# A change to a kernel

A Trainium2 kernel in raw Bass. Each change is traced through the code before it is run; then its result is given, and at the end why.

## The inputs

From the reference program:

~~~python
D_MODEL = 2048
BATCH = 1
SEQ = 256
DEPTH = 2
N_A_LAYERS = DEPTH // 2
N_B_LAYERS = DEPTH - N_A_LAYERS
RWKV_HEAD = 64
RWKV_HEADS = D_MODEL // RWKV_HEAD
D_DECAY_LORA = max(32, int(round(1.8 * D_MODEL ** 0.5 / 32)) * 32)
D_AAA_LORA = max(32, int(round(1.8 * D_MODEL ** 0.5 / 32)) * 32)
D_GATE_LORA = max(32, int(round(0.6 * D_MODEL ** 0.8 / 32)) * 32)
GN_EPS = 64e-5
MOBA_HEAD_DIM = 128
MOBA_HEADS = D_MODEL // MOBA_HEAD_DIM
MOBA_BLOCK = 256
MOBA_TOPK = 3
MOBA_Q_CHUNK = 32
NEG = -1e30
D_FF = ((8 * D_MODEL // 3 + 255) // 256) * 256
ALPHA = (2 * DEPTH) ** 0.25
BETA = (8 * DEPTH) ** -0.25
LN_EPS = 1e-5
kernel_name = "yoco_rwkv7_moba_deepnorm"
_drawn_inputs = setup_inputs
def setup_inputs(seed: int = 0) -> dict:
    key = jax.random.key(seed)
    ks = iter(jax.random.split(key, 40))
    f32 = jnp.float32
    D, F, H, N = D_MODEL, D_FF, RWKV_HEADS, RWKV_HEAD
    A, Bn = N_A_LAYERS, N_B_LAYERS
    HD = MOBA_HEADS * MOBA_HEAD_DIM
    def dense(shape, fan_in, scale=1.0):
        return jax.random.normal(next(ks), shape, f32) * (scale * fan_in ** -0.5)
    def noise(shape, s):
        return jax.random.normal(next(ks), shape, f32) * s
    ratio = jnp.arange(D, dtype=f32) / (D - 1)
    w0_base = -6.0 + 5.0 * ratio ** 0.85 + 0.5
    return {
        "x": jax.random.normal(next(ks), (BATCH, SEQ, D), f32),
        "a_mix": jax.random.uniform(next(ks), (A, 6, D), f32, 0.1, 0.9),
        "a_w_r": dense((A, D, D), D),
        "a_w_k": dense((A, D, D), D),
        "a_w_v": dense((A, D, D), D),
        "a_w_o": dense((A, D, D), D, BETA),
        "a_w0": w0_base[None, :] + noise((A, D), 0.1),
        "a_w1": dense((A, D, D_DECAY_LORA), D, 0.1),
        "a_w2": dense((A, D_DECAY_LORA, D), D_DECAY_LORA, 0.1),
        "a_a0": noise((A, D), 0.1),
        "a_a1": dense((A, D, D_AAA_LORA), D, 0.1),
        "a_a2": dense((A, D_AAA_LORA, D), D_AAA_LORA, 0.1),
        "a_g1": dense((A, D, D_GATE_LORA), D),
        "a_g2": dense((A, D_GATE_LORA, D), D_GATE_LORA),
        "a_k_k": 0.85 + noise((A, D), 0.02),
        "a_k_a": 1.0 + noise((A, D), 0.02),
        "a_r_k": -0.04 + noise((A, H, N), 0.02),
        "a_lnx_w": 1.0 + noise((A, D), 0.02),
        "a_lnx_b": noise((A, D), 0.02),
        "kv_w_k": dense((D, HD), D),
        "kv_w_v": dense((D, HD), D),
        "b_w_q": dense((Bn, D, HD), D),
        "b_w_o": dense((Bn, HD, D), HD, BETA),
        "ffn_w_gate": dense((DEPTH, D, F), D),
        "ffn_w_up": dense((DEPTH, D, F), D),
        "ffn_w_down": dense((DEPTH, F, D), F, BETA),
        "ln1_w": 1.0 + noise((DEPTH, D), 0.02),
        "ln1_b": noise((DEPTH, D), 0.02),
        "ln2_w": 1.0 + noise((DEPTH, D), 0.02),
        "ln2_b": noise((DEPTH, D), 0.02),
    }
def setup_inputs(seed=0):
    import zlib
    import numpy as np
    out = dict(_drawn_inputs(seed))
    spreads = {}
    factors = {'a_w1': 8.0,
     'a_w2': 8.0,
     'a_a0': 5.771,
     'a_a1': 8.0,
     'a_a2': 8.0,
     'a_k_k': 8.0,
     'a_k_a': 8.0,
     'a_r_k': 7.811,
     'a_lnx_w': 8.0,
     'a_lnx_b': 8.0}
    for name, (base, spread) in spreads.items():
        noise = np.random.default_rng([zlib.crc32(name.encode()), seed]).standard_normal(out[name].shape)
        drawn = base * np.exp(spread * noise) if base else spread * noise
        out[name] = __import__('jax').numpy.asarray(drawn.astype(out[name].dtype))
    for name, factor in factors.items():
        out[name] = (out[name] * factor).astype(out[name].dtype)
    return out
~~~

## The kernel

This version passes the check below. Parts that the changes do not touch are left out, as marked.

~~~python
from contextlib import ExitStack
import numpy as np
import concourse.bass as bass
from concourse import mybir
F32 = mybir.dt.float32
F32R = mybir.dt.float32r
ALU = mybir.AluOpType
ACT = mybir.ActivationFunctionType
AX = mybir.AxisListType
P = 128
D = 2048
T = 256
TT = T // P
KT = D // P
NB = 512
NJ = D // NB
# ... lines 17 to 25 left out
HD = 64
CHUNK = 64
PAIRS = D // P
LEVELS = 6
HEADS = 16
DEPTH = 2
ALPHA = float((2 * DEPTH) ** 0.25)
LN_EPS = 1e-5
GN_EPS = 64e-5
NEG = -1e30
# ... lines 36 to 42 stand in the diff
    s, t = i[:, None], i[None, :]
    same = s // CHUNK == t // CHUNK
    c = np.zeros((P, C_END), np.float32)
    c[:, C_ID:C_ID + P] = s == t
# ... lines 47 to 58 stand in the diff
    c[:, C_CAP:C_CAP + P] = cap
    c[:, C_CAP + P:C_CAP + 2 * P] = 3e38
    c[:, C_CAP + 2 * P:C_CAP + 3 * P] = cap
    return c
# ... lines 63 to 71 left out
class Count:
    def __init__(self, sem):
        self.sem, self.base, self.n = sem, 0, 0
    def up(self, ins):
        ins.then_inc(self.sem, 1)
        self.n += 1
    def now(self, back=0):
        return self.base + (self.n - back)
    def enter(self, i, per):
        self.start, self.per = self.n, per
        self.base = i * per + self.start
        self.n = 0
    def leave(self, trips):
        assert self.n == self.per, (self.n, self.per)
        self.base, self.n = 0, self.start + trips * self.per
def trunk(nc, x, rows, rwkv_rows, lora, w, consts, ln_rows, y):
    with ExitStack() as ctx:
        def sem(name):
            return ctx.enter_context(nc.semaphore(name))
        def sb(name, shape, dt=F32, stack=ctx):
            return stack.enter_context(nc.sbuf_tensor(name, shape, dt))
# ... lines 93 to 95 left out
        ident = sb("ident", [P, P])
        mixT = sb("mixT", [P, 6 * KT])
        lnT = sb("lnT", [P, 2 * 2 * 2 * KT])
        stats = sb("stats", [P, TT, NJ, 6])
        mv = sb("mv", [P, TT, 2])
# ... lines 101 to 107 stand in the diff
        ahi = sb("ahi", [P, KT, T], F32R)
        alo = sb("alo", [P, KT, T], F32R)
        with ExitStack() as early:
            big = sb("big", [P, 124 * 256], stack=early)
        common = sb("common", [P, 36 * 256])
        hThi = sb("hThi", [P, FT, T], F32R)
        hTlo = sb("hTlo", [P, FT, T], F32R)
        ps = ctx.enter_context(nc.psum_tensor("ps", [P, 8, NB], F32))
        def carve(base, at, *shape):
            n = int(np.prod(shape))
            v = base[:, at:at + n]
            if len(shape) == 1:
                return v
            names = "abcd"[:len(shape)]
            return v.rearrange(f"p ({' '.join(names)}) -> p {' '.join(names)}", **{q: n for q, n in zip(names[:-1], shape[:-1])})
        KB = 256
        K_ = carve(big, 0, TT, D)
        L_ = carve(big, 16 * KB, TT, D)
# ... lines 126 to 129 left out
        R_ = carve(big, 40 * KB, TT, D)
        V_ = carve(big, 56 * KB, TT, D)
        A_ = carve(big, 72 * KB, TT, D)
# ... lines 133 to 135 left out
        rowsl = carve(big, 122 * KB, P)
        xn = K_
        w1 = carve(big, 56 * KB, KT, LR)
        a1 = carve(big, 62 * KB, KT, LR)
        g1 = carve(big, 40 * KB, KT, LG)
# ... lines 141 to 180 stand in the diff
        ntmp = carve(big, 36 * KB, TT, NB)
        H = carve(common, 0, TT, D)
        Zn = carve(common, 16 * KB, TT, D)
        ltmp = carve(common, 32 * KB, 2, KC, T)
        gtmp = carve(common, 32 * KB, TT, NB)
# ... lines 186 to 197 left out
        raw_landed = [sem(f"raw_landed{s}") for s in range(RING)]
        hi_done, split_done, chunk_used = sem("hi_done"), sem("split_done"), sem("chunk_used")
        bank_free = [sem("bank_free0"), sem("bank_free1")]
        x_in, rows_in, g1_in, wa1_in, wa2_in, id_in = (sem(n) for n in ("x_in", "rows_in", "g1_in", "wa1_in", "wa2_in", "id_in"))
        xt_made, xt_copied, xx_done, rows_made = (
            sem(n) for n in ("xt_made", "xt_copied", "xx_done", "rows_made"))
        lmix_done, lora1_made, lora1_copied, ones_set, lora2_made, lora2_copied = (
            sem(n) for n in ("lmix_done", "lora1_made", "lora1_copied", "ones_set", "lora2_made", "lora2_copied"))
# ... lines 206 to 214 stand in the diff
        z_tr, z_tr_done = sem("z_tr"), sem("z_tr_done")
        xhat_done, ln_tr, ln_aff, ln_hi, h_done = (sem(n) for n in ("xhat_done", "ln_tr", "ln_aff", "ln_hi", "h_done"))
        h_tr, hhi_done, hlo_done = (sem(n) for n in ("h_tr", "hhi_done", "hlo_done"))
        anames = "qk_staged v_staged qk_tr qkt_set s_made s_capped nm_set p_set p_normed pt_made pt_set o_made ohi_set olo_set"
        t_ = {n: sem("t_" + n) for n in anames.split()}
        y_out = sem("y_out")
        block = ctx.enter_context(nc.Block())
        @block.sync
        def _(sp):
            def chunk(c, s, src):
                if not isinstance(c, int) or c >= RING:
                    sp.wait_ge(split_done, c - (RING - 1))
                sp.dma_start(raw[:, s], src.rearrange("(k p) n -> p k n", p=P)).then_inc(raw_landed[s], 16)
# ... lines 228 to 232 left out
            def blocks(c0, mats, kt, n):
                per = len(mats) * kt // KC
                if per % RING:
                    with sp.Fori(0, n // 2) as i:
                        for b in range(2):
                            for j in range(kt // KC):
                                c = b * (kt // KC) + j
                                chunk(i * (2 * per) + (c0 + c), c % RING,
                                      mats[0][j * KC * P:(j + 1) * KC * P, bass.ds(i * (2 * NB) + b * NB, NB)])
                else:
                    with sp.Fori(0, n) as i:
                        stream(i * per + c0, mats, kt, bass.ds(i * NB, NB))
# ... lines 245 to 257 left out
            yv = y[0].rearrange("(t p) d -> p t d", p=P)
            for t in range(TT):
                sp.wait_ge(h_done, 3 * TT + t + 1)
                sp.dma_start(yv[:, t], H[:, t]).then_inc(y_out, 16)
            sp.wait_ge(y_out, 16 * TT)
        @block.gpsimd
        def _(pool):
            xv = x[0].rearrange("(t p) d -> p t d", p=P)
            nc.gpsimd.dma_start(ident[:], consts[:, C_ID:C_ID + P]).then_inc(id_in, 16)
# ... lines 267 to 272 left out
            pool.wait_ge(xt_made, KT // KC)
            for dst, m, bias in ((w2, "w2", "w0"), (a2, "a2", "a0")):
                nc.gpsimd.dma_start(dst[0:LR], lora[m]).then_inc(wa2_in, 16)
                nc.gpsimd.dma_start(dst[LR:LR + 1], lora[bias]).then_inc(wa2_in, 16)
            pool.wait_ge(mix_done, 3 * (KT // KC))
            for n in range(NJ):
                if n >= 2:
                    pool.wait_ge(nk_done, n - 1)
# ... lines 281 to 313 stand in the diff
            def load_wb(n, ready, value):
                pool.wait_ge(ready, value)
                nc.gpsimd.dma_start(wb, lnw(n)).then_inc(wb_in, 16)
            load_wb(0, z_tr, KT // KC)
# ... lines 318 to 322 left out
        def _(pe):
            mm, tr = nc.tensor.matmul, nc.tensor.transpose
# ... lines 325 to 353 left out
            tr(ps[:, 0, 0:6 * KT], rowsn[0:6 * KT], ident[0:6 * KT, 0:6 * KT]).then_inc(rows_made, 1)
            tr(ps[:, 2, 0:P], rowsl, ident[:]).then_inc(rows_made, 1)
# ... lines 356 to 379 left out
                              m[0:LR + 1, (n % NJ) * NB:(n % NJ + 1) * NB], start=True, stop=True)
                last.then_inc(lora2_made, 1)
            for n in range(3):
                pe.wait_ge(act_ready, (n + 1) * KT // KC)
# ... lines 384 to 399 stand in the diff
                    mm(ps[:, b, 0:T], tri_i, flat, start=True, stop=True)
                    mm(ps[:, b, T:2 * T], tri_e, flat, start=True, stop=True)
                    for t in range(TT):
                        last = mm(ps[:, b + 1, 2 * t:2 * t + 2], ln.Ls[:, t, :], ind, start=True, stop=True)
                    last.then_inc(q["cum_made"], 1)
                for ln, q, b in both:
                    pe.wait_ge(q["rt_done"], one)
                    for t in range(TT):
                        for n, src in enumerate((ln.at, ln.rt)):
                            tr(ps[:, b + 2, (t * 2 + n) * P:(t * 2 + n + 1) * P], src[:, t, :], ident[:])
                    for n, src in enumerate((ln.bh, ln.kh)):
                        for t in range(TT):
                            last = tr(ps[:, b + 3, (n * TT + t) * P:(n * TT + t + 1) * P], src[:, t, :], ident[:])
# ... lines 413 to 468 stand in the diff
                            continue
# ... lines 470 to 490 stand in the diff
            pe.wait_ge(g2_in, 16)
            for s in range(2):
                pe.wait_ge(lq[s]["y_set"], PAIRS // 2)
# ... lines 494 to 500 left out
            def transpose_act(src, made, made0, done, done0, first_wait):
# ... lines 502 to 510 left out
            transpose_act(R_, z_tr, 0, z_tr_done, 0, lambda: pe.wait_ge(gated, NJ))
# ... lines 512 to 542 left out
            with pe.Fori(0, HEADS) as h:
                one = h + 1
                pe.wait_ge(t_["qk_staged"], one)
                for i in range(4):
                    src = (Qs, Ks)[i // 2]
# ... lines 548 to 565 left out
        def _(act):
# ... lines 567 to 588 left out
            for n in range(2 * NJ):
                act.wait_ge(lora2_made, n + 1)
                dst = (L_, A_)[n // NJ][:, :, (n % NJ) * NB:(n % NJ + 1) * NB]
# ... lines 592 to 598 left out
            def project_v(c0):
                for b in range(NJ):
# ... lines 601 to 606 left out
                    nc.scalar.copy(V_[:, :, b * NB:(b + 1) * NB], ps[:, 2 * (b % 2):2 * (b % 2) + 2, :]).then_inc(bank_free[b % 2], 1)
            for n, dst in enumerate((K_, R_, V_)):
                for g in range(KT // KC):
                    act.wait_ge(mix_done, n * (KT // KC) + g + 1)
                    nc.scalar.copy(ahi[:, g * KC:(g + 1) * KC], mtmp[:, g % 2]).then_inc(mixhi_done, 1)
# ... lines 612 to 617 left out
            def recur(i):
                one = i + 1
                both = [(lanes[s], lq[s], lanes[s].bank) for s in range(2)]
                for s, (ln, q, b) in enumerate(both):
                    cs = bass.ds(i * (2 * P) + s * P, P)
                    nc.scalar.copy(ln.Ls, L_[:, :, cs]).then_inc(q["ls_set"], 1)
                for s, (ln, q, b) in enumerate(both):
                    nc.scalar.copy(ln.Vs, V_[:, :, bass.ds(i * (2 * P) + s * P, P)])
                for ln, q, b in both:
                    act.wait_ge(q["cum_made"], one)
                    ci = ps[:, b, 0:T].rearrange("p (t c) -> p t c", t=TT)
                    A(ln.Pi, ci, ACT.Exp)
                    A(ln.Pn, ci, ACT.Exp, scale=-1.0)
                    A(ln.Pe, ps[:, b, T:2 * T].rearrange("p (t c) -> p t c", t=TT), ACT.Exp)
                    A(ln.PC, ps[:, b + 1, 0:4], ACT.Exp).then_inc(q["decay_done"], 1)
                for ln, q, b in both:
# ... lines 634 to 658 stand in the diff
                act.wait_ge(z_tr, g + 1)
                nc.scalar.copy(ahi[:, g * KC:(g + 1) * KC], ps[:, 4 + g % 4, :].rearrange("p (k t) -> p k t", k=KC)).then_inc(mixhi_done, 1)
            def quiet_jobs(c0, n, kt, last=False):
# ... lines 662 to 711 left out
            with act.Fori(0, HEADS) as h:
                one = h + 1
# ... lines 714 to 728 left out
        def _(dve):
            V = nc.vector
            step = Count(dve_step)
            def then(ins):
                step.up(ins)
                dve.wait_ge(dve_step, step.now())
            def rsqrt(dst, src, t):
                I32 = mybir.dt.int32
                then(V.tensor_scalar(t.bitcast(I32), src.bitcast(I32), 1, None, ALU.logical_shift_right))
                then(V.tensor_scalar(dst.bitcast(I32), t.bitcast(I32), -1.0, float(0x5F3759DF), ALU.mult, ALU.add))
                for _ in range(3):
                    then(V.tensor_tensor(t, dst, dst, ALU.mult))
                    then(V.scalar_tensor_tensor(out=t, in0=t, scalar=-0.5, in1=src, op0=ALU.mult, op1=ALU.mult))
                    then(V.scalar_tensor_tensor(out=dst, in0=t, scalar=1.5, in1=dst, op0=ALU.add, op1=ALU.mult))
# ... lines 743 to 790 left out
            def normalise(n, part):
                cs = slice(n * NB, (n + 1) * NB)
# ... lines 793 to 801 left out
                if part == 0:
                    dve.wait_ge(npar_in[n % 2], 16 * (n // 2 + 1))
                    V.tensor_tensor(kn, k_, k_k, ALU.mult).then_inc(sq_asked, 1)
# ... lines 805 to 823 left out
            def bcast_row(v):
                return v.unsqueeze(1).broadcast_to([P, TT, v.shape[-1]])
            for b in range(2):
                dve.wait_ge(bank_free[b], 5)
            for n in range(NJ):
# ... lines 829 to 868 stand in the diff
                for c in range(4):
                    t, rc = c // 2, slice((c % 2) * CHUNK, (c % 2 + 1) * CHUNK)
                    if c:
# ... lines 872 to 914 stand in the diff
                V.tensor_tensor(R_[:, :, c], R_[:, :, c], ps[:, 4 + 2 * (n % 2):6 + 2 * (n % 2), :], ALU.mult).then_inc(gated, 1)
            for g in range(KT // KC):
                dve.wait_ge(mixhi_done, 3 * (KT // KC) + g + 1)
                V.tensor_tensor(alo[:, g * KC:(g + 1) * KC], ps[:, 4 + g % 4, :].rearrange("p (k t) -> p k t", k=KC),
                                ahi[:, g * KC:(g + 1) * KC].bitcast(F32), ALU.subtract).then_inc(z_tr_done, 1)
            def residual(c0, kt, n, last=False):
                per = kt // KC
                for b in range(NJ):
                    left = per if not (last and b == NJ - 1) else per - RING
                    first = c0 + b * per + RING
                    for ch in range(left):
                        s = (first + ch) % RING
                        dve.wait_ge(hi_done, first + ch + 1)
                        V.tensor_tensor(wlo[:, s], raw[:, s], whi[:, s].bitcast(F32), ALU.subtract).then_inc(split_done, 1)
# ... lines 929 to 931 left out
                    cs = slice(b * NB, (b + 1) * NB)
                    V.scalar_tensor_tensor(out=Zn[:, :, cs], in0=H[:, :, cs], scalar=ALPHA, in1=ps[:, 2 * (b % 2):2 * (b % 2) + 2, :],
                                           op0=ALU.mult, op1=ALU.add).then_inc(bank_free[b % 2], 1)
# ... lines 935 to 988 left out
            with dve.Fori(0, HEADS) as h:
                step.enter(h, 3)
                one = h + 1
# ... lines 992 to 1011 left out
def kernel(**inputs):
# ... lines 1013 to 1019 left out
        return nc.dram_tensor(name, a.shape, mybir.dt.from_np(a.dtype), kind="ExternalInput").ap()
# ... lines 1021 to 1023 left out
    rwkv_rows = give("rwkv_rows", np.stack([i["a_k_k"][0], i["a_k_a"][0], i["a_r_k"][0].reshape(D), i["a_lnx_w"][0], i["a_lnx_b"][0]]))
# ... lines 1025 to 1029 left out
    ln = give("ln_rows", np.stack([np.stack([np.stack([i[f"ln{n}_w"][l], i[f"ln{n}_b"][l]]) for n in (1, 2)]) for l in range(DEPTH)]))
# ... lines 1031 to 1034 left out
~~~

## The check

Each version is built for the chip and then run in the instruction-level simulator with its race detector on. The run must end, and the outputs must be finite and agree with the reference within bounds. A version can fail by a data race, a semaphore race, a deadlock, NaN or inf, wrong values, a read of memory that it has not written, or a refusal by the build. The simulator fills memory that was never written with NaN and refuses most reads of bytes that still belong to an earlier tile.

## Change 1, to the kernel above

~~~diff
--- before.py
+++ after.py
@@ -36,7 +36,7 @@
 SCALE = float(P) ** -0.5
 DECAY = float(np.exp(-0.5))
 C_ID, C_TI, C_TE, C_IND, C_AR, C_LM, C_I2, C_BD, C_CAP = np.cumsum(
-    [0, P, P, P, 2, 2 * CHUNK, LEVELS * CHUNK, CHUNK, P]).tolist()
+    [0, P, P, P, 2, 2 * P, LEVELS * CHUNK, CHUNK, P]).tolist()
 C_END = C_CAP + 3 * P
 def constants():
     i = np.arange(P)
@@ -47,12 +47,12 @@
     c[:, C_TI:C_TI + P] = np.where(same & (s <= t), -DECAY, 0)
     c[:, C_TE:C_TE + P] = np.where(same & (s < t), -DECAY, 0)
     c[:, C_IND:C_IND + 2] = np.where(s // CHUNK == np.arange(2)[None, :], -DECAY, 0)
+    c[:, C_AR:C_AR + P] = same & (s < t)
+    c[:, C_AR + P:C_AR + 2 * P] = same & (s <= t)
     r, u = s % CHUNK, np.arange(CHUNK)[None, :]
-    c[:, C_AR:C_AR + CHUNK] = r < u
-    c[:, C_AR + CHUNK:C_AR + 2 * CHUNK] = r <= u
     for l in range(LEVELS):
         m = 2 ** l
-        c[:, C_LM + l * CHUNK:C_LM + (l + 1) * CHUNK] = (r // (2 * m) == u // (2 * m)) & (u // m % 2 == 1) & (r // m % 2 == 0)
+        c[:, C_LM + l * CHUNK:C_LM + (l + 1) * CHUNK] = (r == u) | ((r // (2 * m) == u // (2 * m)) & (r // m % 2 == 1) & (u // m % 2 == 0))
     c[:, C_I2:C_I2 + CHUNK] = r == u
     c[:, C_BD:C_BD + P] = s // HD == t // HD
     cap = np.where(t <= s, 3e38, NEG / SCALE)
@@ -101,7 +101,7 @@
         var = sb("var", [P, TT])
         rstd = sb("rstd", [P, TT])
         small = sb("small", [P, 32])
-        gsm = sb("gsm", [P, 3, 2, 4])
+        gsm = sb("gsm", [P, 5, 8])
         nsmall = sb("nsmall", [P, 48])
         with ExitStack() as early:
             a2t = sb("a2t", [P, 8192], stack=early)
@@ -141,40 +141,36 @@
         w2 = carve(big, 0, D)
         a2 = carve(big, 8 * KB, D)
         g2 = carve(big, 56 * KB, 2, D)
-        at_ = [0, 104 * KB]
+        places = [[a2t, 0, 8192], [big, 104 * KB, 124 * KB], [big, 36 * KB, 40 * KB], [big, 32 * KB, 34 * KB]]
         def tmp(*shape):
             n = int(np.prod(shape))
-            if at_[0] + n <= 8192:
-                at_[0] += n
-                return carve(a2t, at_[0] - n, *shape)
-            at_[1] += n
-            assert at_[1] <= 124 * KB
-            return carve(big, at_[1] - n, *shape)
+            place = next(p for p in places if p[1] + n <= p[2])
+            place[1] += n
+            return carve(place[0], place[1] - n, *shape)
         tri_i, tri_e, ind = tmp(P), tmp(P), tmp(2)
-        mask_ar, mask_lv, eye2, mask_bd = tmp(2 * CHUNK), tmp(LEVELS, CHUNK), tmp(CHUNK), tmp(P)
+        mask_ar, mask_lv, eye2, mask_bd = tmp(2 * P), tmp(LEVELS, CHUNK), tmp(CHUNK), tmp(P)
         class Lane:
             def __init__(self, n):
                 self.bank = 4 * n
-                self.par = tmp(2, P)
-                self.small = tmp(10, 4)
-                self.PC = self.small[:, 8, :]
+                self.G = tmp(2, 4, 2, P)
+                self.Zd, self.XTd = tmp(4, P), tmp(4, P)
                 self.Ls, self.Vs = tmp(TT, P), tmp(TT, P)
-                self.Pi, self.Pn, self.Pe = tmp(TT, P), tmp(TT, P), tmp(TT, P)
                 self.bh, self.kh = tmp(TT, P), tmp(TT, P)
                 self.arT = tmp(TT, 2, P)
                 self.bkT = tmp(2, TT, P)
-                self.G = tmp(4, 4, CHUNK)
+                self.Pi, self.Pn, self.Pe = tmp(TT, P), tmp(TT, P), tmp(TT, P)
                 self.Z = tmp(4, CHUNK)
-                self.AmT = tmp(2, 4, CHUNK)
-                self.S = tmp(3, P)
-                self.at, self.rt, self.yy = self.Pe, self.Pi, self.Pn
-                self.XX = self.bkT.rearrange("p a t (b c) -> p a (t b) c", c=CHUNK)
-                self.AV = self.Z
+                self.at, self.rt = self.Pe, self.Pi
+                self.X, self.XT = (self.bkT[:, n].rearrange("p t (b c) -> p (t b) c", c=CHUNK) for n in range(2))
+                self.AV = self.Ls.rearrange("p t (b c) -> p (t b) c", c=CHUNK)
                 self.U = self.Pi
-                self.WT = self.AmT[:, 0].rearrange("p (t c) k -> p t (c k)", t=TT)
-                self.yq = self.Z.rearrange("p (t c) k -> p t (c k)", t=TT)
-                self.bon = self.Ls
+                self.WT = self.Pn
+                self.S = self.bkT.rearrange("p a t c -> p (a t) c")
         lanes = [Lane(0), Lane(1)]
+        for ln in lanes:
+            ln.PC = tmp(4)
+        par = tmp(2, 2 * P)
+        y_sq, bonus = (ln.G.rearrange("p n j x c -> p (n j x c)")[:, 0:4 * P].rearrange("p (t c) -> p t c", t=TT) for ln in lanes)
         KN_ = carve(big, 88 * KB, TT, D)
         bsum = sb("bsum", [P, TT, 2 * PAIRS])
         npar = [carve(big, (104 + 6 * n) * KB, 3, NB) for n in range(2)]
@@ -206,9 +202,10 @@
         mix_done, mixhi_done, act_ready = sem("mix_done"), sem("mixhi_done"), sem("act_ready")
         dve_step, act_step = sem("dve_step"), sem("act_step")
         masks_in, g2_in, h0_in, wb_in, cap_in = (sem(n) for n in ("masks_in", "g2_in", "h0_in", "wb_in", "cap_in"))
-        names = ("ls_set cum_made decay_done rt_done tr_made arT_set bkT_set g_made g_set am_set z_made z_set x_made x_set "
-                 "av_made av_set uh_made u_set wt_made wt_set pu_made ps_made s_set y_made y_set zz_done par_in")
+        names = ("ls_set cum_made decay_done rt_done tr_made arT_set bkT_set g_made g_set gk_set z_made z_set zd_set x_made x_set "
+                 "xt_made xt_set xtd_set av_made av_set uh_made u_set wt_made wt_set pu_made ps_made s_set y_made y_set")
         lq = [{n: sem(f"lane{s}_{n}") for n in names.split()} for s in range(2)]
+        par_in, zz_done, zeros_set = sem("par_in"), sem("zz_done"), sem("zeros_set")
         npar_in, sq_asked, sq_done = [sem("npar_in0"), sem("npar_in1")], sem("sq_asked"), sem("sq_done")
         nk_done = sem("nk_done")
         gate_made, gated = sem("gate_made"), sem("gated")
@@ -281,33 +278,17 @@
                 nc.gpsimd.dma_start(npar[n % 2], rwkv_rows[0:3, n * NB:(n + 1) * NB].partition_broadcast(P)).then_inc(npar_in[n % 2], 16)
             pool.wait_ge(chunk_used, 12 * CJ)
             nc.gpsimd.dma_start(a2t[:, 0:C_CAP - C_TI], consts[:, C_TI:C_CAP]).then_inc(masks_in, 16)
-            def load_par(p, s):
-                cs = bass.ds(p * P, P) if not isinstance(p, int) else slice(p * P, (p + 1) * P)
-                nc.gpsimd.dma_start(lanes[s].par, rwkv_rows[3:5, cs].partition_broadcast(P)).then_inc(lq[s]["par_in"], 16)
+            def load_par(cs):
+                nc.gpsimd.dma_start(par, rwkv_rows[3:5, cs].partition_broadcast(P)).then_inc(par_in, 16)
+            load_par(slice(0, 2 * P))
             pool.wait_ge(nk_done, NJ)
-            for s in range(2):
-                load_par(s, s)
-            pool.wait_ge(masks_in, 16)
-            def levels(i):
-                for l in range(LEVELS):
-                    for s, ln in enumerate(lanes):
-                        q = lq[s]
-                        if l == 0:
-                            pool.wait_ge(q["g_set"], i + 1)
-                        if l >= 2:
-                            pool.wait_ge(q["z_made"], i * LEVELS + (l - 1))
-                        if l == 2:
-                            pool.wait_ge(q["x_set"], i * LEVELS + 1)
-                        nc.gpsimd.tensor_tensor(ln.AmT[:, l % 2], ln.G[:, :, 0, :], mask_lv[:, l].unsqueeze(1).broadcast_to([P, 4, CHUNK]),
-                                                ALU.mult).then_inc(q["am_set"], 1)
+            for ln in lanes:
+                nc.gpsimd.memset(ln.Zd, 0.0)
+                nc.gpsimd.memset(ln.XTd, 0.0).then_inc(zeros_set, 1)
             with pool.Fori(0, PAIRS // 2 - 1) as i:
-                levels(i)
-                for s in range(2):
-                    pool.wait_ge(lq[s]["zz_done"], i + 1)
-                    load_par(i * 2 + (2 + s), s)
-            levels(PAIRS // 2 - 1)
-            for s in range(2):
-                pool.wait_ge(lq[s]["zz_done"], PAIRS // 2)
+                pool.wait_ge(zz_done, i + 1)
+                load_par(bass.ds(i * (2 * P) + 2 * P, 2 * P))
+            pool.wait_ge(zz_done, PAIRS // 2)
             nc.gpsimd.dma_start(g2, lora["g2"].rearrange("(k p) n -> p k n", p=P)).then_inc(g2_in, 16)
             nc.gpsimd.dma_start(H, xv).then_inc(h0_in, 16)
             lnw = lambda n: ln_rows[n // 2, n % 2].partition_broadcast(P)
@@ -384,16 +365,19 @@
                 jobs(n * NJ * CJ, n * NJ, NJ, KT, ahi, alo)
             for b in range(2):
                 pe.wait_ge(bank_free[b], 7)
-            def chunks(fn):
-                for c in range(2):
-                    last = fn(c, slice(c * CHUNK, (c + 1) * CHUNK))
+            def rows_of(c):
+                return c // 2, slice((c % 2) * CHUNK, (c % 2 + 1) * CHUNK)
+            def blocks(out, lhs, rhs, **kw):
+                for j in range(4):
+                    last = mm(out(j), lhs(j), rhs(j), start=True, stop=True)
                 return last
-            def wait64(ready, value):
-                pe.wait_ge(ready, value)
-                pe.wait_ge(masks_in, 16)
             def recur(i):
                 one = i + 1
                 both = [(lanes[s], lq[s], lanes[s].bank) for s in range(2)]
+                def compact(bank):
+                    return lambda j: ps[:, bank, j * CHUNK:(j + 1) * CHUNK]
+                def v_of(m):
+                    return lambda j: m[:, j % 2, (j // 2) * HD:(j // 2 + 1) * HD]
                 for ln, q, b in both:
                     pe.wait_ge(q["ls_set"], one)
                     flat = ln.Ls.rearrange("p t c -> p (t c)")
@@ -413,56 +397,57 @@
                     last.then_inc(q["tr_made"], 1)
                 for ln, q, b in both:
                     pe.wait_ge(q["arT_set"], one)
-                    wait64(q["bkT_set"], one)
-                    for t in range(TT):
-                        for n in range(2):
+                    pe.wait_ge(q["bkT_set"], one)
+                    for n in range(2):
+                        for t in range(TT):
                             for h in range(2):
                                 hh = slice(h * HD, (h + 1) * HD)
-                                at0 = t * 2 * P + n * P
-                                last = chunks(lambda c, rc: mm(ps[rc, b + 2 + h, at0:at0 + P], ln.bkT[hh, n, t, rc], ln.arT[hh, t, :, rc],
-                                                               start=True, stop=True))
-                    last.then_inc(q["g_made"], 1)
+                                last = mm(ps[:, b + 2 * n + h, t * T:(t + 1) * T], ln.bkT[hh, n, t, :],
+                                          ln.arT[hh, t].rearrange("p x c -> p (x c)"), start=True, stop=True)
+                        last.then_inc(q["g_made"], 1)
                 for l in range(LEVELS):
                     for ln, q, b in both:
+                        if l == 0:
+                            pe.wait_ge(q["g_set"], one)
+                        elif l == 1:
+                            pe.wait_ge(q["z_set"], i * LEVELS + 1)
+                        else:
+                            pe.wait_ge(q["x_set"], i * (LEVELS - 2) + (l - 1))
+                        blocks(compact(b), lambda j: ln.G[:, 0, j, 0, :],
+                               lambda j: ln.X[:, j, :] if l else eye2).then_inc(q["z_made"], 1)
+                    if l == 0:
+                        for ln, q, b in both:
+                            pe.wait_ge(q["gk_set"], one)
+                            blocks(compact(b + 2), lambda j: ln.G[:, 1, j, 0, :], v_of(ln.Vs)).then_inc(q["av_made"], 1)
+                    elif l < LEVELS - 1:
+                        for ln, q, b in both:
+                            pe.wait_ge(q["xtd_set"], i * LEVELS + l)
+                            pe.wait_ge(q["z_set"], i * LEVELS + (l + 1))
+                            blocks(compact(b + 1), lambda j: ln.XTd[:, j, :], lambda j: ln.Z[:, j, :]).then_inc(q["x_made"], 1)
+                    for ln, q, b in both:
                         if l:
-                            pe.wait_ge(q["x_set"], i * LEVELS + l)
-                        wait64(q["am_set"], i * LEVELS + (l + 1))
-                        for j in range(4):
-                            last = chunks(lambda c, rc: mm(ps[rc, b, j * CHUNK:(j + 1) * CHUNK], ln.AmT[rc, l % 2, j, :],
-                                                           ln.XX[rc, 0, j, :] if l else eye2[rc], start=True, stop=True))
-                        last.then_inc(q["z_made"], 1)
-                    for ln, q, b in both:
-                        if l == 0:
-                            continue
-                        wait64(q["z_set"], i * (LEVELS - 1) + l)
-                        if l < LEVELS - 1:
-                            for j in range(4):
-                                chunks(lambda c, rc: mm(ps[rc, b + 1, j * CHUNK:(j + 1) * CHUNK], ln.XX[rc, 1, j, :], ln.Z[rc, j, :],
-                                                        start=True, stop=True))
-                        for j in range(4):
-                            last = chunks(lambda c, rc: mm(ps[rc, b + 1, (4 + j) * CHUNK:(5 + j) * CHUNK], ln.Z[rc, j, :], ln.XX[rc, 1, j, :],
-                                                           start=True, stop=True))
-                        last.then_inc(q["x_made"], 1)
+                            pe.wait_ge(q["xt_set"], i * (LEVELS - 1) + l)
+                        pe.wait_ge(q["zd_set"], i * LEVELS + (l + 1))
+                        blocks(compact(b + 3), lambda j: ln.Zd[:, j, :],
+                               lambda j: ln.XT[:, j, :] if l else eye2).then_inc(q["xt_made"], 1)
+                for ln, q, b in both:
+                    pe.wait_ge(q["xtd_set"], one * LEVELS)
+                    for t in range(TT):
+                        for h in range(2):
+                            last = mm(ps[h * HD:(h + 1) * HD, b + 1, t * P:(t + 1) * P], ln.at[:, t, h * HD:(h + 1) * HD],
+                                      ln.XTd[:, 2 * h + t, :], start=True, stop=True)
+                    last.then_inc(q["wt_made"], 1)
+                    pe.wait_ge(q["av_set"], one)
+                    blocks(lambda j: v_of(ps[:, b + 2, T:2 * T].rearrange("p (t c) -> p t c", t=TT))(j), lambda j: ln.XTd[:, j, :],
+                           lambda j: ln.AV[:, j, :]).then_inc(q["uh_made"], 1)
+                def y_part(ln, b, n, rhs, j, **kw):
+                    t, hh = j % 2, slice((j // 2) * HD, (j // 2 + 1) * HD)
+                    return mm(ps[:, b + 3, t * P + hh.start:t * P + hh.stop], ln.G[:, n, j, 1, :], rhs[:, t, hh], skip_group_check=True, **kw)
                 for ln, q, b in both:
                     for j in range(4):
-                        last = chunks(lambda c, rc: mm(ps[rc, b + 2, j * HD:(j + 1) * HD], ln.G[rc, j, 2, :],
-                                                       ln.Vs[rc, j % 2, (j // 2) * HD:(j // 2 + 1) * HD], start=True, stop=True))
-                    last.then_inc(q["av_made"], 1)
-                for ln, q, b in both:
-                    wait64(q["x_set"], one * LEVELS)
-                    for h in range(2):
-                        for t in range(TT):
-                            last = chunks(lambda c, rc: mm(ps[h * HD:(h + 1) * HD, b + 1 + 2 * c, t * CHUNK:(t + 1) * CHUNK],
-                                                           ln.at[rc, t, h * HD:(h + 1) * HD], ln.XX[rc, 1, 2 * h + t, :], start=True, stop=True))
-                    last.then_inc(q["wt_made"], 1)
-                for ln, q, b in both:
-                    wait64(q["av_set"], one)
-                    for j in range(4):
-                        o = T + (j % 2) * P + (j // 2) * HD
-                        last = chunks(lambda c, rc: mm(ps[rc, b + 2, o:o + HD], ln.XX[rc, 1, j, :], ln.AV[rc, j, :], start=True, stop=True))
-                    last.then_inc(q["uh_made"], 1)
+                        y_part(ln, b, 1, ln.Vs, j, start=(j == 0), stop=False)
                 for c in range(4):
-                    t, rc = c // 2, slice((c % 2) * CHUNK, (c % 2 + 1) * CHUNK)
+                    t, rc = rows_of(c)
                     for ln, q, b in both:
                         if c == 0:
                             pe.wait_ge(q["wt_set"], one)
@@ -470,21 +455,24 @@
                         pe.wait_ge(q["s_set"], i * 3 + c)
                         mm(ps[rc, b, 0:P], ln.WT[:, t, rc], ln.S[:, c - 1, :], start=True, stop=True).then_inc(q["pu_made"], 1)
                     for ln, q, b in both:
+                        if c:
+                            if c < 3:
+                                mm(ps[:, b + 2, 0:P], ident[:], ln.S[:, c - 1, :], start=True, stop=False)
+                                mm(ps[:, b + 2, 0:P], ln.kh[rc, t, :], ln.Vs[rc, t, :], start=False, stop=False)
+                            mm(ps[rc, b + 3, t * P:(t + 1) * P], ln.arT[:, t, 1, rc], ln.S[:, c - 1, :],
+                               start=False, stop=False, skip_group_check=True)
+                    for ln, q, b in both:
                         pe.wait_ge(q["u_set"], i * 4 + (c + 1))
+                        if c == 0:
+                            mm(ps[:, b + 2, 0:P], ln.kh[rc, t, :], ln.Vs[rc, t, :], start=True, stop=False)
                         if c < 3:
-                            mm(ps[:, b + 2, 0:P], ln.kh[rc, t, :], ln.Vs[rc, t, :], start=True, stop=False)
                             mm(ps[:, b + 2, 0:P], ln.bh[rc, t, :], ln.U[rc, t, :], start=False, stop=True).then_inc(q["ps_made"], 1)
-                for ln, q, b in both:
-                    for n, rhs in ((1, ln.U), (3, ln.Vs)):
-                        for j in range(4):
-                            t, hh = j % 2, slice((j // 2) * HD, (j // 2 + 1) * HD)
-                            chunks(lambda c, rc: mm(ps[rc, b + 3, t * P + hh.start:t * P + hh.stop], ln.G[rc, j, n, :], rhs[rc, t, hh],
-                                                    start=(j == 0 and n == 1), stop=False, skip_group_check=True))
-                    for c in range(1, 4):
-                        t, rc = c // 2, slice((c % 2) * CHUNK, (c % 2 + 1) * CHUNK)
-                        last = mm(ps[rc, b + 3, t * P:(t + 1) * P], ln.arT[:, t, 1, rc], ln.S[:, c - 1, :],
-                                  start=False, stop=(c == 3), skip_group_check=True)
-                    last.then_inc(q["y_made"], 1)
+                    if c % 2:
+                        for ln, q, b in both:
+                            y_part(ln, b, 0, ln.U, t, start=False, stop=False)
+                            last = y_part(ln, b, 0, ln.U, 2 + t, start=False, stop=(c == 3))
+                            if c == 3:
+                                last.then_inc(q["y_made"], 1)
             pe.wait_ge(masks_in, 16)
             with pe.Fori(0, PAIRS // 2) as i:
                 recur(i)
@@ -634,25 +622,30 @@
                     act.wait_ge(q["tr_made"], one)
                     nc.scalar.copy(ln.arT, ps[:, b + 2, :].rearrange("p (t a b) -> p t a b", t=TT, a=2)).then_inc(q["arT_set"], 1)
                     nc.scalar.copy(ln.bkT, ps[:, b + 3, :].rearrange("p (a t b) -> p a t b", a=2, t=TT)).then_inc(q["bkT_set"], 1)
-                for l in range(1, LEVELS):
+                def diagonal(dst, src):
+                    for c in range(2):
+                        rc = slice(c * CHUNK, (c + 1) * CHUNK)
+                        last = nc.scalar.copy(dst[rc, :, rc], src[rc])
+                    return last
+                for l in range(LEVELS):
                     for ln, q, b in both:
-                        act.wait_ge(q["z_made"], i * LEVELS + (l + 1))
-                        nc.scalar.copy(ln.Z, ps[:, b, 0:T].rearrange("p (a b) -> p a b", a=4)).then_inc(q["z_set"], 1)
-                for ln, q, b in both:
-                    act.wait_ge(q["av_made"], one)
-                    act.wait_ge(q["x_set"], one * LEVELS)
-                    nc.scalar.copy(ln.AV, ps[:, b + 2, 0:T].rearrange("p (a b) -> p a b", a=4)).then_inc(q["av_set"], 1)
+                        act.wait_ge(q["z_set"], i * LEVELS + (l + 1))
+                        diagonal(ln.Zd, ln.Z if l else ln.X).then_inc(q["zd_set"], 1)
+                    if l == 0:
+                        for ln, q, b in both:
+                            act.wait_ge(q["av_made"], one)
+                            nc.scalar.copy(ln.AV, ps[:, b + 2, 0:T].rearrange("p (a b) -> p a b", a=4)).then_inc(q["av_set"], 1)
+                    for ln, q, b in both:
+                        act.wait_ge(q["xt_made"], i * LEVELS + (l + 1))
+                        diagonal(ln.XTd, ps[:, b + 3, 0:T].rearrange("p (a b) -> p a b", a=4)).then_inc(q["xtd_set"], 1)
                 for ln, q, b in both:
                     act.wait_ge(q["wt_made"], one)
-                    for c in range(2):
-                        last = nc.scalar.copy(ln.WT[:, :, c * CHUNK:(c + 1) * CHUNK],
-                                              ps[:, b + 1 + 2 * c, 0:P].rearrange("p (t b) -> p t b", t=TT))
-                    last.then_inc(q["wt_set"], 1)
-                for ln, q, b in both:
+                    nc.scalar.copy(ln.WT, ps[:, b + 1, 0:T].rearrange("p (t b) -> p t b", t=TT)).then_inc(q["wt_set"], 1)
+                for s, (ln, q, b) in enumerate(both):
                     act.wait_ge(q["y_made"], one)
-                    nc.scalar.copy(ln.yy, ps[:, b + 3, 0:T].rearrange("p (t b) -> p t b", t=TT)).then_inc(q["y_set"], 1)
-                for ln, q, b in both:
-                    act.wait_ge(q["zz_done"], one)
+                    nc.scalar.copy(R_[:, :, bass.ds(i * (2 * P) + s * P, P)],
+                                   ps[:, b + 3, 0:T].rearrange("p (t b) -> p t b", t=TT)).then_inc(q["y_set"], 1)
+            act.wait_ge(zeros_set, 2)
             with act.Fori(0, PAIRS // 2) as i:
                 recur(i)
             for g in range(KT // KC):
@@ -829,40 +822,43 @@
                 for part in range(4):
                     split_lo(2 * NJ * CJ + n * CJ + RING + 2 * part, 2, 2 * part % RING)
                     normalise(n, part)
-            def heads(v):
-                return v.rearrange("p t (h i) -> p (t h) i", h=2)
-            def bcast_head(v):
-                return v.unsqueeze(2).broadcast_to([P, 4, HD])
             dve.wait_ge(masks_in, 16)
             def recur(i):
                 one = i + 1
                 both = [(lanes[s], lq[s], lanes[s].bank) for s in range(2)]
-                def each(fn):
-                    for s in range(2):
-                        step.up(fn(lanes[s], s))
-                    dve.wait_ge(dve_step, step.now())
-                cs = [bass.ds(i * (2 * P) + s * P, P) for s in range(2)]
                 for s, (ln, q, b) in enumerate(both):
+                    cs = bass.ds(i * (2 * P) + s * P, P)
                     dve.wait_ge(q["decay_done"], one)
-                    V.scalar_tensor_tensor(out=ln.at, in0=KN_[:, :, cs[s]], scalar=-1.0, in1=ln.Pe, op0=ALU.mult, op1=ALU.mult)
-                    V.tensor_tensor(ln.bh, A_[:, :, cs[s]], ln.Pn, ALU.mult)
-                    V.tensor_tensor(ln.kh, K_[:, :, cs[s]], ln.Pn, ALU.mult)
-                    V.tensor_tensor(ln.rt, R_[:, :, cs[s]], ln.Pi, ALU.mult).then_inc(q["rt_done"], 1)
+                    V.scalar_tensor_tensor(out=ln.at, in0=KN_[:, :, cs], scalar=-1.0, in1=ln.Pe, op0=ALU.mult, op1=ALU.mult)
+                    V.tensor_tensor(ln.bh, A_[:, :, cs], ln.Pn, ALU.mult)
+                    V.tensor_tensor(ln.kh, K_[:, :, cs], ln.Pn, ALU.mult)
+                    V.tensor_tensor(ln.rt, R_[:, :, cs], ln.Pi, ALU.mult).then_inc(q["rt_done"], 1)
+                if not isinstance(i, int):
+                    group_norm(i - 1)
+                def masked(ln, b, n):
+                    return V.tensor_tensor(ln.G[:, n].rearrange("p j x c -> p j (x c)"), ps[:, b + 2 * n:b + 2 * n + 2, :].rearrange("p h (t c) -> p (h t) c", t=TT),
+                                           mask_ar.unsqueeze(1).broadcast_to([P, 4, 2 * P]), ALU.mult)
                 for ln, q, b in both:
-                    dve.wait_ge(q["g_made"], one)
-                    V.tensor_tensor(ln.G.rearrange("p j (n a) c -> p (j n) (a c)", n=2), ps[:, b + 2:b + 4, :].rearrange("p h (j a) -> p (h j) a", a=P),
-                                    mask_ar.unsqueeze(1).broadcast_to([P, 8, P]), ALU.mult).then_inc(q["g_set"], 1)
-                eye = eye2.unsqueeze(1).broadcast_to([P, 4, CHUNK])
+                    dve.wait_ge(q["g_made"], i * 2 + 1)
+                    then(masked(ln, b, 0))
+                    V.tensor_tensor(ln.G[:, 0, :, 0, :], ln.G[:, 0, :, 0, :], ident[:].unsqueeze(1).broadcast_to([P, 4, P]),
+                                    ALU.add).then_inc(q["g_set"], 1)
                 for ln, q, b in both:
-                    dve.wait_ge(q["z_made"], i * LEVELS + 1)
-                    V.tensor_tensor(ln.XX[:, 0], ps[:, b, 0:T].rearrange("p (a b) -> p a b", a=4), eye, ALU.add)
-                    V.tensor_tensor(ln.XX[:, 1], ln.AmT[:, 0], eye, ALU.add).then_inc(q["x_set"], 1)
-                for l in range(1, LEVELS):
+                    dve.wait_ge(q["g_made"], one * 2)
+                    masked(ln, b, 1).then_inc(q["gk_set"], 1)
+                for l in range(LEVELS):
                     for ln, q, b in both:
-                        dve.wait_ge(q["x_made"], i * (LEVELS - 1) + l)
-                        n = slice(0, 2) if l < LEVELS - 1 else slice(1, 2)
-                        V.tensor_tensor(ln.XX[:, n], ps[:, b + 1, :].rearrange("p (n a b) -> p n a b", n=2, a=4)[:, n], ln.XX[:, n],
-                                        ALU.add).then_inc(q["x_set"], 1)
+                        dve.wait_ge(q["z_made"], i * LEVELS + (l + 1))
+                        V.tensor_tensor(ln.Z if l else ln.X, ps[:, b, 0:T].rearrange("p (a b) -> p a b", a=4),
+                                        mask_lv[:, l].unsqueeze(1).broadcast_to([P, 4, CHUNK]), ALU.mult).then_inc(q["z_set"], 1)
+                    if 0 < l < LEVELS - 1:
+                        for ln, q, b in both:
+                            dve.wait_ge(q["x_made"], i * (LEVELS - 2) + l)
+                            V.tensor_copy(ln.X, ps[:, b + 1, 0:T].rearrange("p (a b) -> p a b", a=4)).then_inc(q["x_set"], 1)
+                    if l < LEVELS - 1:
+                        for ln, q, b in both:
+                            dve.wait_ge(q["xt_made"], i * LEVELS + (l + 1))
+                            V.tensor_copy(ln.XT, ps[:, b + 3, 0:T].rearrange("p (a b) -> p a b", a=4)).then_inc(q["xt_set"], 1)
                 for ln, q, b in both:
                     dve.wait_ge(q["uh_made"], one)
                     V.tensor_copy(ln.U, ps[:, b + 2, T:2 * T].rearrange("p (t b) -> p t b", t=TT)).then_inc(q["u_set"], 1)
@@ -872,43 +868,42 @@
                         for ln, q, b in both:
                             dve.wait_ge(q["pu_made"], i * 3 + c)
                             V.tensor_tensor(ln.U[rc, t], ps[rc, b, 0:P], ln.U[rc, t], ALU.add).then_inc(q["u_set"], 1)
-                    if c == 3:
-                        continue
-                    for ln, q, b in both:
-                        dve.wait_ge(q["ps_made"], i * 3 + (c + 1))
-                        src = ps[:, b + 2, 0:P]
-                        if c:
-                            then(V.tensor_tensor(ln.yq[:, 0], src, ln.S[:, c - 1], ALU.add))
-                            src = ln.yq[:, 0]
-                        V.scalar_tensor_tensor(out=ln.S[:, c], in0=src, scalar=ln.PC[:, c:c + 1], in1=mask_bd, op0=ALU.mult,
-                                               op1=ALU.mult).then_inc(q["s_set"], 1)
-                for ln, q, b in both:
-                    dve.wait_ge(q["y_set"], one)
-                    dve.wait_ge(q["par_in"], one * 16)
-                each(lambda ln, s: V.tensor_reduce(ln.small[:, 3, :], heads(ln.yy), AX.X, ALU.add))
-                each(lambda ln, s: V.tensor_scalar(ln.small[:, 4, :], ln.small[:, 3, :], 1.0 / HD, None, ALU.mult))
-                each(lambda ln, s: V.tensor_tensor(heads(ln.yy), heads(ln.yy), bcast_head(ln.small[:, 4, :]), ALU.subtract))
-                each(lambda ln, s: V.tensor_tensor(ln.yq, ln.yy, ln.yy, ALU.mult))
-                each(lambda ln, s: V.tensor_reduce(ln.small[:, 5, :], heads(ln.yq), AX.X, ALU.add))
-                each(lambda ln, s: V.tensor_scalar(gsm[:, 0, s], ln.small[:, 5, :], 1.0 / HD, GN_EPS, ALU.mult, ALU.add))
-                rsqrt(*(gsm[:, j].rearrange("p a b -> p (a b)") for j in (1, 0, 2)))
-                each(lambda ln, s: V.tensor_tensor(heads(ln.yy), heads(ln.yy), bcast_head(gsm[:, 1, s]), ALU.mult))
-                each(lambda ln, s: V.tensor_tensor(ln.yy, ln.yy, bcast_row(ln.par[:, 0]), ALU.mult))
-                for s, (ln, q, b) in enumerate(both):
-                    for t in range(TT):
-                        V.tensor_tensor(ln.bon[:, t].rearrange("p (h i) -> p h i", h=2), ln.Vs[:, t].rearrange("p (h i) -> p h i", h=2),
-                                        bsum[:, t, bass.ds(i * 4 + 2 * s, 2)].unsqueeze(2).broadcast_to([P, 2, HD]), ALU.mult)
-                each(lambda ln, s: V.tensor_tensor(ln.yy, ln.yy, bcast_row(ln.par[:, 1]), ALU.add))
-                for s, (ln, q, b) in enumerate(both):
-                    V.tensor_tensor(R_[:, :, cs[s]], ln.yy, ln.bon, ALU.add).then_inc(q["zz_done"], 1)
+                    if c < 3:
+                        for ln, q, b in both:
+                            dve.wait_ge(q["ps_made"], i * 3 + (c + 1))
+                            V.scalar_tensor_tensor(out=ln.S[:, c], in0=ps[:, b + 2, 0:P], scalar=ln.PC[:, c:c + 1], in1=mask_bd, op0=ALU.mult,
+                                                   op1=ALU.mult).then_inc(q["s_set"], 1)
+            def group_norm(i):
+                for q in lq:
+                    dve.wait_ge(q["y_set"], i + 1)
+                dve.wait_ge(par_in, i * 16 + 16)
+                cs = bass.ds(i * (2 * P), 2 * P)
+                yv, vv = R_[:, :, cs], V_[:, :, cs]
+                def heads(v):
+                    return v.rearrange("p t (h i) -> p t h i", i=HD)
+                def per_head(v):
+                    return v.rearrange("p (t h) -> p t h", t=TT).unsqueeze(3).broadcast_to([P, TT, 4, HD])
+                V.tensor_tensor(heads(bonus), heads(vv), bsum[:, :, bass.ds(i * 4, 4)].unsqueeze(3).broadcast_to([P, TT, 4, HD]), ALU.mult)
+                then(V.tensor_reduce(gsm[:, 0].rearrange("p (t h) -> p t h", t=TT), heads(yv), AX.X, ALU.add))
+                then(V.tensor_scalar(gsm[:, 1], gsm[:, 0], 1.0 / HD, None, ALU.mult))
+                then(V.tensor_tensor(heads(yv), heads(yv), per_head(gsm[:, 1]), ALU.subtract))
+                then(V.tensor_tensor(y_sq, yv, yv, ALU.mult))
+                then(V.tensor_reduce(gsm[:, 0].rearrange("p (t h) -> p t h", t=TT), heads(y_sq), AX.X, ALU.add))
+                then(V.tensor_scalar(gsm[:, 2], gsm[:, 0], 1.0 / HD, GN_EPS, ALU.mult, ALU.add))
+                rsqrt(gsm[:, 3], gsm[:, 2], gsm[:, 4])
+                then(V.tensor_tensor(heads(yv), heads(yv), per_head(gsm[:, 3]), ALU.mult))
+                then(V.tensor_tensor(yv, yv, bcast_row(par[:, 0]), ALU.mult))
+                then(V.tensor_tensor(yv, yv, bcast_row(par[:, 1]), ALU.add))
+                V.tensor_tensor(yv, yv, bonus, ALU.add).then_inc(zz_done, 1)
             dve.wait_ge(bank_free[0], 7)
             dve.wait_ge(bank_free[1], 7)
-            with dve.Fori(0, PAIRS // 2) as i:
-                step.enter(i, 2 * 2 + 2 * 9 + 11)
-                recur(i)
-                step.leave(PAIRS // 2)
-            for s in range(2):
-                dve.wait_ge(lq[s]["zz_done"], PAIRS // 2)
+            recur(0)
+            with dve.Fori(0, PAIRS // 2 - 1) as i:
+                step.enter(i, 2 + 20)
+                recur(i + 1)
+                step.leave(PAIRS // 2 - 1)
+            group_norm(PAIRS // 2 - 1)
+            dve.wait_ge(zz_done, PAIRS // 2)
             for n in range(NJ):
                 dve.wait_ge(gate_made, n + 1)
                 c = slice(n * NB, (n + 1) * NB)
~~~

### Trace

1. The diff, hunk by hunk.
 - `C_AR` grows to 2*P columns, and the AR and level masks change.
 - `gsm` becomes [P, 5, 8].
 - `tmp` now draws from four `places`. Lanes get a larger G, and Zd and XTd, while X, XT, AV, WT and S are aliases. `par` (2 x 256) and `y_sq`/`bonus` are shared.
 - Semaphores: `gk_set`, `zd_set`, `xt_*` and `xtd_set` are new. `par_in` and `zz_done` become single, and `zeros_set` is added.
 - Pool: `load_par` moves above `pool.wait_ge(nk_done, NJ)`, the `levels` work goes, and two memsets per lane appear.
 - PE: full 128-row block matmuls, new use of banks b to b+3, and y accumulated in bank b+3.
 - ACT: `diagonal` copies, with y copied into R_.
 - DVE: masked G, Z/X/XT copies, and `group_norm` one trip behind.

2. Constants. C_CAP - C_TI = 128+128+2+256+384+64+128 = 1090. The `tmp` calls take 128, 128, 2, 256, 384, 64, 128, in the same order from a2t 0, so one DMA fills the masks. This closes.

3. Allocation. One Lane is G 2048, Zd and XTd 1024, Ls and Vs 512, bh and kh 512, arT 512, bkT 512, P* 768, Z 256, which is 6144.
 - Lane 0 ends at a2t 7234.
 - Lane 1: G goes to big 104 KB (0..2048) and Zd to a2t (7746). XTd goes to big (2560), Ls to a2t (8002), then Vs, bh, kh, arT, bkT, Pi, Pn, Pe run to 5120, exactly 20 KB. Z does not fit in either and goes to big 36 KB, 0..256.
 - The two PC take a2t 8002..8010. `par` needs 512: a2t would reach 8522 > 8192 and the second place is full, so `par` is big 36 KB + 256..768.
 - The `next` finds a place every time, so the build does not stop here.

4. What else lives at 36 KB? `ntmp = carve(big, 36 * KB, TT, NB)` covers 36..40 KB, all of `par` and lane 1's Z. Does anything order the par load behind the users of `ntmp`? The load is issued after `pool.wait_ge(chunk_used, 12 * CJ)` and before `nk_done, NJ`. The earlier pool loop waits at most `nk_done` 2 (n = 3).
 - With `ltmp` of 2*KC*T words in the 1024 words left of `common`, KC is 2 and CJ is 8. The threshold is 96.
 - DVE runs `split_lo(2 * NJ * CJ + n * CJ + RING + 2 * part, 2, ...)`, then `normalise(n, part)`. If RING is 4, chunks 94 and 95 are split at n = 3, part 1, before `normalise(3, 1)`. Thus `chunk_used` can reach 96 while parts 1 to 3 of the last normalise are still to run.
 - The body of `normalise` is largely left out, so its use of `ntmp` is not printed. The name and the removed order (load after `nk_done`) make an overlap likely, not proven.

5. Step count. `recur` has two `then(masked ...)`. `group_norm` has 6 + (2 + 9) + 3 = 20. The declared `2 + 20` matches. `recur(0)` leaves n = 2, which `enter` takes as start. This closes.

6. Does the lagged `group_norm` touch live data? `y_sq` and `bonus` are lane G's first 512 words. They are written after trip i's rt_done and before masked G of trip i. PE's last reads of the previous G precede `y_made`, behind `y_set`, which `group_norm` awaits. `bonus` is then read before masked writes on the same DVE queue, with a `then` on the earlier steps. This closes as far as cross-engine order goes.

7. Pool memsets. Zd, then XTd with `zeros_set`, wait for `nk_done` NJ, and ACT waits `zeros_set` 2 before its loop. PE reads only after ACT's `zd_set`/`xtd_set`. Off-diagonal blocks are therefore zero, not unwritten.

8. Does the y accumulation clear itself? y_part j = 0 has `start=True` on bank b+3 over all 128 partitions, and every later write there has `start=False`. The Trainium skill's PSUM page says such a start clears the bank's bits, so the later columns overwrite first and then add. U terms follow with `u_set` for c = 1 and c = 3. This closes.

9. Bank b and b+1. z goes to bank b, read only by DVE (`ps[:, b, 0:T]`). x goes to b+1, read only by DVE. PE's rewrites of b wait on later flags that follow `z_set`. One reader per bank, so no pair to compare.

10. Bank b+3 in the levels. PE: `blocks(compact(b + 3), ...).then_inc(q["xt_made"], 1)`. Who reads it?
 - ACT: `act.wait_ge(q["xt_made"], i * LEVELS + (l + 1))`, then `diagonal(ln.XTd, ps[:, b + 3, 0:T]...)`.
 - DVE, for l < 5: `dve.wait_ge(q["xt_made"], i * LEVELS + (l + 1))`, then `V.tensor_copy(ln.XT, ps[:, b + 3, 0:T]...)`.

 Trip 0, l = 0, lane 0: both wait for 1 on the same semaphore and both then read bank 3, partitions 0-127. Is there an order? ACT's next signal is `xtd_set`, awaited by PE only. DVE's is `xt_set`, awaited by PE only. Neither waits for the other. For l = 2, both wait for 3, with the same result; at l = 5 DVE makes no copy, so that last level is clear. Lane 1 repeats it on bank 7.

11. Does a read beside a read matter? The skill's PSUM page states that ScalarE and VectorE reading one bank and quadrant together raise `PSUM_COLLISION`, reads against reads included, and colliding readers get wrong data. Elsewhere the code keeps such readers apart: `mixhi_done` orders ACT's read of bank 4 + g%4 before DVE's subtract. Here no such line exists. One `xt_made` increment releases both engines, so overlap is the normal case.

12. Does PE rewrite b+3 safely? The next xt waits on `xt_set` and `zd_set`. `xtd_set` l is awaited by x at level l for 1..4, and that x precedes xt on PE, so ACT's read is finished for those levels. At l = 5, the xt write waits only `xt_set` 5 and `zd_set` 6; `zd_set` 6 follows ACT's level-4 diagonal on its queue. That rewrite closes.

13. Weighing. The bank b+3 conflict between ACT and DVE recurs at five levels of every trip and is fully on printed lines. The `par` load over `ntmp` is a likely second unordered access, reached earlier in the run, but it rests on unprinted lines. Both belong to one class, so the forecast is an unordered access with a PSUM bank conflict, with the rest of the arithmetic looking consistent.

Verdict before the run: it fails with a data race (chance of passing: 10 in 100).

### Result

The version failed with a data race.

~~~text
RaceCondition: Single-core race (core 0)
WRITE(big) without proper synchronization with prior op READ(big) which is DVE instruction #316, but this WRITE is only synchronized with DVE instructions through #300. The current op is SDMA packets on SWDGE queue 0 (qPoolDynamic) engines 0,1,2,3,4,5,6,7,8,9,10,11,12,13,14,15 (#16 on engine 0).
Prior Instruction I-9040 : DVE TensorScalarPtr wait:S[dve_step]>=69 out=[dt.float32@big_set+1536:[[31744, 128], [2048, 2], [1, 512]]] in=[dt.float32@big_set+9216:[[31744, 128], [1, 1024]], 1, dt.float32@big_set+1536:[[31744, 128], [2048, 2], [1, 512]]] op0=AluOpType.add reverse0=False op1=AluOpType.mult reverse1=False apply_transpose=False is_tensor_scalar_addr=False is_scalar_tensor_tensor=True is_tensor_tensor_scan=False negate_second_output=False  update:S[dve_step]++1
Current Instruction I-1587 :  PL DMACopy out=[dt.float32@big_set+9472:[[31744, 128], [256, 2], [1, 256]]] in=[dt.float32@rwkv_rows_set+6144:[[0, 128], [2048, 2], [1, 256]]] queue=qPoolDynamic mode=Copy oob_is_err=True cce_op=AluOpType.bypass single_packet=False ant_dge_precooked=False  update:S[par_in]+=16
~~~

## Trying a fix

Step 4 found this fault. The DMA raising `par_in` writes `big` from 9472, inside `ntmp` (9216, 1024 words), which DVE #316 reads; the write is ordered only through #300. The load must follow `pool.wait_ge(nk_done, NJ)`. The later loads already wait for `zz_done`.

~~~diff
--- before.py
+++ after.py
@@ -281,6 +281,6 @@
             def load_par(cs):
                 nc.gpsimd.dma_start(par, rwkv_rows[3:5, cs].partition_broadcast(P)).then_inc(par_in, 16)
+            pool.wait_ge(nk_done, NJ)
             load_par(slice(0, 2 * P))
-            pool.wait_ge(nk_done, NJ)
             for ln in lanes:
                 nc.gpsimd.memset(ln.Zd, 0.0)
~~~

The first load of `par` now starts after all four normalised column blocks, so it likely follows every use of `ntmp`; where `nk_done` is raised is not printed. No count or space changes, and `group_norm` still waits for `par_in`. A second fault may have been hidden, above all the unordered ACT and DVE reads of bank b+3, if the check reports reads against reads. The other orders traced close. Chance of passing: 85 in 100.

The patched version failed with a data race.

~~~text
PsumBankConflict: PSUM bank conflict (core 0): Activation READ(ps) and the earlier DVE READ(ps) both use PSUM bank 3, partitions 0-31, and nothing orders them: the earlier instruction is DVE instruction #344 and engine Activation is only synchronized with DVE instructions through #343. Two engines may not access one 2048-byte PSUM bank within the same 32-partition quadrant at the same time, reads included and whether or not their bytes overlap (here partitions 0-127 on DVE and 0-63 on Activation): the bank is one single-ported RAM per partition and the hardware does not arbitrate. On trn2 the NEFF runs to completion and NRT reports TRAINIUM_NC_ERROR_TYPE_PSUM_COLLISION (NRT_EXEC_COMPLETED_WITH_ERR, code 1004), a colliding read can return corrupted data and a colliding Activation or DVE write is mostly dropped; measured for every pairing of a PE write, an Activation read or write and a DVE read or write in one block, clean across quadrants and across banks. Order the two with a semaphore wait, or put them on different banks. (neuron-cc's scheduler fences such pairs, in a pass concours
~~~

### A second try, on top of the first

The race on `par` is gone; a fault that it hid now shows, the one of steps 10 and 11. Activation's READ, on partitions 0-63, is the first half of `diagonal` from `ps[:, b + 3, 0:T]`. The DVE READ is #344, on partitions 0-127: after the two lanes' `z_set` instructions, through #343, it is lane 0's `V.tensor_copy(ln.XT, ...)` at l = 0, bank 3. One `xt_made` releases both. The end of the message is cut. A repair can order the two reads at l = 0 to 4, in both lanes; at l = 5 DVE makes no copy. `xt_set` already marks the DVE copy, five times a trip, so ACT can wait for `i * (LEVELS - 1) + (l + 1)`. That copy waits for nothing from this `diagonal`, so no cycle forms. A DVE wait for `xtd_set` would serve too, but would put both `diagonal` copies ahead of `xt_set`.

~~~diff
--- before.py
+++ after.py
@@ -638,4 +638,6 @@
                     for ln, q, b in both:
                         act.wait_ge(q["xt_made"], i * LEVELS + (l + 1))
+                        if l < LEVELS - 1:
+                            act.wait_ge(q["xt_set"], i * (LEVELS - 1) + (l + 1))
                         diagonal(ln.XTd, ps[:, b + 3, 0:T].rearrange("p (a b) -> p a b", a=4)).then_inc(q["xtd_set"], 1)
                 for ln, q, b in both:
~~~

ACT's read now follows the DVE copy of the same bank at all five shared levels. The next `xt_set` increment needs a PE product that waits for ACT's next `zd_set`, so it is ordered after this wait. PE's rewrites of b+3 stay covered as in step 12, and no step count or space changes. The other printed reads of banks b to b+3 trace as ordered; left-out lines and the numbers remain the risk. Chance of passing: 88 in 100.

The patched version passed the check.

The run confirms both waits under the check, the second on all five shared levels of both lanes; the patched version was not run on a chip. It cures both faults. The first `par` load no longer overlaps the end of `normalise`, and ACT's `diagonal` no longer overlaps the DVE copy at l = 0 to 4. Where `nk_done` is raised was a guess at left-out lines, which the run bears out. No other printed place needs mending.

## Why change 1 failed

A DMA may overwrite SBUF bytes that another engine's compute reads and writes only when waits order it after their last reader and their last writer. The rule comes from the first message, and a skill page says unsynchronised access to the same memory is a real hazard. Before the change the `nk_done` wait stood before the loads, and `par` lay in `a2t` or at 104 KB and above. The values on a chip could be wrong: the DMA may replace `ntmp` before it is read, or `par` may be lost to a later write of `ntmp`; not run.

The second fault has its own rule: two engines may not use one PSUM bank in the same 32-partition quadrant at the same time, reads included. It comes from the second message and from the Trainium skill's PSUM page. Before the change DVE was the printed reader of the `x_made` results and wrote both halves of `XX` itself, so no ACT read stood beside it in those levels. The change gave `xt_made` two readers.

The trace in hindsight. The forecast was right. The outcome was rested mainly on another fault: steps 10 and 11 (bank b+3) carried the verdict, while step 4 named the race reported first and step 13 held it only "likely". Step 4 rested on left-out `normalise` lines and a guessed RING; the message settles both the overlap and the missing order. The first try's run then reported the fault of steps 10 and 11 as well, and the patched version orders those reads.

Step 5, "`recur(0)` leaves n = 2", is false: the reported instruction already waits for `dve_step` 69 and adds one, so n is at least 72.

Step 9, "One reader per bank", is false: ACT also reads bank b for Pi, Pn and Pe, and bank b+1 for PC and WT.

To carry over. When a scratch allocator gains places that overlap another phase's buffer and a load into it moves above a wait, check that the waits left before the load cover the last reader and the last writer of that buffer. When one semaphore releases two engines onto one PSUM bank in the same 32-partition quadrant, order them even if both only read.
